# A change to a kernel

A Trainium2 kernel in raw Bass. Each change is traced through the code before it is run; then its result is given, and at the end why.

## The inputs

From the reference program:

~~~python
D_MODEL = 1024
BATCH = 1
SEQ = 256
DEPTH = 1
N_META = 16
CONV_CH = D_MODEL
CONV_WIDTH = 31
RET_HEADS = 4
RET_DK = 256
RET_DV = 512
RET_CHUNK = 128
ROPE_BASE = 10000.0
COLS_CONV = 2 * CONV_CH
COLS_Q = RET_HEADS * RET_DK
COLS_K = RET_HEADS * RET_DK
COLS_V = RET_HEADS * RET_DV
COLS_G = RET_HEADS * RET_DV
COLS_GATE = 2 * D_MODEL
PROJ_COLS = COLS_CONV + COLS_Q + COLS_K + COLS_V + COLS_G + COLS_GATE
N_EXPERTS = 32
TOP_K = 4
D_EXPERT = D_MODEL
SWIGLU_LIMIT = 7.0
SWIGLU_ALPHA = 1.702
EXPERT_BLOCK = 128
EPS = 1e-5
kernel_name = "hybrid_conv_retention_moe_block"
_drawn_inputs = setup_inputs
def setup_inputs(seed: int = 0) -> dict:
    key = jax.random.key(seed)
    ks = jax.random.split(key, 24)
    f32 = jnp.float32
    nrm = lambda k, shape, scale: jax.random.normal(k, shape, f32) * scale
    gain = lambda k, shape: 1.0 + 0.02 * jax.random.normal(k, shape, f32)
    return {
        "x": jax.random.normal(ks[0], (BATCH, SEQ, D_MODEL), f32),
        "meta_tokens": nrm(ks[1], (N_META, D_MODEL), 1.0),
        "norm_mix_w": gain(ks[2], (DEPTH, D_MODEL)),
        "w_in": nrm(ks[3], (DEPTH, D_MODEL, PROJ_COLS), D_MODEL ** -0.5),
        "conv_dw_w": nrm(ks[4], (DEPTH, CONV_WIDTH, CONV_CH), CONV_WIDTH ** -0.5),
        "conv_dw_b": nrm(ks[5], (DEPTH, CONV_CH), 0.02),
        "conv_ln_w": gain(ks[6], (DEPTH, CONV_CH)),
        "conv_ln_b": nrm(ks[7], (DEPTH, CONV_CH), 0.02),
        "w_conv_out": nrm(ks[8], (DEPTH, CONV_CH, D_MODEL), CONV_CH ** -0.5),
        "b_conv_out": nrm(ks[9], (DEPTH, D_MODEL), 0.02),
        "ret_gn_w": gain(ks[10], (DEPTH, RET_HEADS * RET_DV)),
        "w_ret_out": nrm(ks[11], (DEPTH, RET_HEADS * RET_DV, D_MODEL), (RET_HEADS * RET_DV) ** -0.5),
        "w_mix_out": nrm(ks[12], (DEPTH, D_MODEL, D_MODEL), D_MODEL ** -0.5),
        "norm_ffn_w": gain(ks[13], (DEPTH, D_MODEL)),
        "w_router": nrm(ks[14], (DEPTH, D_MODEL, N_EXPERTS), D_MODEL ** -0.5),
        "b_router": nrm(ks[15], (DEPTH, N_EXPERTS), 0.01),
        "w_gate_up": nrm(ks[16], (DEPTH, N_EXPERTS, D_MODEL, 2 * D_EXPERT), D_MODEL ** -0.5),
        "b_gate_up": nrm(ks[17], (DEPTH, N_EXPERTS, 2 * D_EXPERT), 0.02),
        "w_down": nrm(ks[18], (DEPTH, N_EXPERTS, D_EXPERT, D_MODEL), D_EXPERT ** -0.5),
        "b_down": nrm(ks[19], (DEPTH, N_EXPERTS, D_MODEL), 0.02),
        "norm_final_w": gain(ks[20], (D_MODEL,)),
    }
def setup_inputs(seed=0):
    import zlib
    import numpy as np
    out = dict(_drawn_inputs(seed))
    spreads = {}
    factors = {'b_gate_up': 5.497, 'b_down': 6.367, 'norm_final_w': 2.958}
    for name, (base, spread) in spreads.items():
        noise = np.random.default_rng([zlib.crc32(name.encode()), seed]).standard_normal(out[name].shape)
        drawn = base * np.exp(spread * noise) if base else spread * noise
        out[name] = __import__('jax').numpy.asarray(drawn.astype(out[name].dtype))
    for name, factor in factors.items():
        out[name] = (out[name] * factor).astype(out[name].dtype)
    return out
~~~

## The kernel

This version passes the check below. Parts that the changes do not touch are left out, as marked.

~~~python
from contextlib import ExitStack
import concourse.bass as bass
from concourse import mybir
F32 = mybir.dt.float32
I32 = mybir.dt.int32
U32 = mybir.dt.uint32
R32 = mybir.dt.float32r
BF16 = mybir.dt.bfloat16
ALU = mybir.AluOpType
ACT = mybir.ActivationFunctionType
AX_X = mybir.AxisListType.X
P = 128
D = 1024
KC = D // P
META = 16
REAL = 256
TT = REAL // P
TALL = META + REAL
TAPS = 31
PADL = TAPS - 1 - META
HEADS = 4
DK = 256
DV = 512
VC = DV // P
UNIT = 256
HID = 512
NE = 32
TOPK = 4
SLOTS = 64
MAXB = 48
LOADS = 12
AHEAD = 4
PLACES = 16
FIXED = 28
KEPT = 24
HW = KC * UNIT // 2
HS = 4
Y3 = KC * REAL + 256
IN_RET = 8 * TAPS - 9
EPS = 1e-5
LIMIT = 7.0
ALPHA = 1.702
TAP0, LNW, LNB, BCO, GNW, FNW = 0, 256, 264, 272, 280, 296
NPAR = 304
class Chain:
    def __init__(self, eng, sem):
        self.eng, self.sem, self.base, self.n = eng, sem, 0, 0
    def did(self, ins):
        ins.then_inc(self.sem, 1)
        self.n += 1
    def wait(self, back=0):
        self.eng.wait_ge(self.sem, self.base + (self.n - back))
    def enter(self, i, per):
        self.start, self.per = self.base + self.n, per
        self.base, self.n = i * per + self.start, 0
    def leave(self, trips):
        assert self.n == self.per, (self.n, self.per)
        self.base, self.n = self.start + trips * self.per, 0
def build_block(nc, a, out):
    with ExitStack() as ctx:
        def sb(name, shape, dt=F32):
            return ctx.enter_context(nc.sbuf_tensor(name, shape, dt))
        def sem(name):
            return ctx.enter_context(nc.semaphore(name))
        pb = ctx.enter_context(nc.psum_tensor("pb", [P, 8, 512], F32))
# ... lines 66 to 87 left out
        before = sb("before", [P, P])
# ... lines 89 to 110 left out
        def pair_of(rows, n):
            views = [parts[0:rows, pair_at[0] + c * n:pair_at[0] + (c + 1) * n] for c in range(2)]
            pair_at[0] += 2 * n
            return views
# ... lines 115 to 122 left out
        at = [0]
        def tmp(*shape):
            n = 1
            for s in shape:
                n *= s
            v = flat[:, at[0]:at[0] + n]
            at[0] += n
            assert at[0] <= n_scratch
            if len(shape) == 2:
                v = v.rearrange("p (a b) -> p a b", a=shape[0])
            return v
# ... lines 134 to 171 left out
        at[0] = 3072
# ... lines 173 to 223 left out
        min_rdy, clip_rdy, sig_rdy, prod_rdy, act_rdy = (
            sem(n) for n in ("min_rdy", "clip_rdy", "sig_rdy", "prod_rdy", "act_rdy"))
        turned, at_rdy = sem("turned"), sem("at_rdy")
        down_done, y_rdy, scat_done = sem("down_done"), sem("y_rdy"), sem("scat_done")
        ght_done, gslot_rdy, hotT_rdy = sem("ght_done"), sem("gslot_rdy"), sem("hotT_rdy")
        hot_rdy, gathered, xt_rdy = sem("hot_rdy"), sem("gathered"), sem("xt_rdy")
        gh_rdy, sel_rdy, sel_used, slot_step = sem("gh_rdy"), sem("sel_rdy"), sem("sel_used"), sem("slot_step")
        zeroed, b3_step, x3_rdy, xr_rdy = sem("zeroed"), sem("b3_step"), sem("x3_rdy"), sem("xr_rdy")
# ... lines 232 to 235 left out
        def expert_src(e, of, i):
            if isinstance(e, int):
                return of[e, i, :, :]
            return of[bass.ds(e, 1), i, :, :].rearrange("o p n -> p (o n)")
        UC = D // UNIT
        U_A, U_B = 0, UC
        U_Q, U_K, U_V, U_G, U_GA, U_GB = 2 * UC, 3 * UC, 4 * UC, 6 * UC, 8 * UC, 9 * UC
        GATE0 = 2 * UC + 6 * HEADS
        RET0, CONV0 = GATE0 + 2 * UC, GATE0 + 3 * UC
        LRET, LCONV, LMIX = RET0, RET0 + 2 * UC, RET0 + 3 * UC
        def place(u):
            s = (u + 4) % 6
            return s, sum(1 for v in range(u + 1) if (v + 4) % 6 == s)
        def bank_sems(f):
            return (b_full, b_free) if f % 2 else (a_full, a_free)
        def m_raw(u, c):
            s = place(u)[0]
            return ring[:, s, :, :].rearrange("p a b -> p (a b)")[:, c * HW:(c + 1) * HW]
        def place_at(n, count=1):
            if n < 4:
                return split_w[:, n * 2 * D:(n + count) * 2 * D]
            if n < 8:
                return late_w[:, (n - 4) * 2 * D:(n - 4 + count) * 2 * D]
            first = n_scratch - 4 * D + (n - 8) * 2 * D
            return work[:, first:first + count * 2 * D]
        def kept_at(part):
            if part < 2:
                return kept[:, part * 2 * D:(part + 1) * 2 * D]
            return (cv, hw)[part - 2][:, :, :].rearrange("p a b -> p (a b)")
# ... lines 265 to 267 left out
        def _(sp):
            def load(u, src, col):
                s = place(u)[0]
                if u >= 6:
                    before_ = u - 6
                    if before_ < LMIX:
                        sp.wait_ge(m_lo, 2 * before_ + 2)
                sp.dma_start(ring[:, s, :, :].rearrange("p a b -> p (a b)"), src[col, :, :]).then_inc(landed[s], 16)
            def four(i, e):
                b = (i - 1) // 3
                of, q = ((w_dn, 0), (w_gu, 1), (w_gu, 0))[i % 3] if i else (w_gu, 0)
                x = e + (b + 1 if i % 3 == 2 else b) if i else 0
                sp.dma_start(place_at(4 * (i % 4), 4), expert_src(x, of, q)).then_inc(e_in[i % 4], 16)
            def pair_of_four(i, e, half):
                b = (i - 1) // 3
                of, q = ((w_dn, 0), (w_gu, 1), (w_gu, 0))[i % 3]
                x = e + (b + 1 if i % 3 == 2 else b)
                sp.dma_start(place_at(4 * (i % 4) + 2 * half, 2),
                             expert_src(x, of, q)[:, half * 4 * D:(half + 1) * 4 * D]).then_inc(e_in[i % 4], 16)
            def used(i):
                return 4 * i + 4
            def keep(part):
                e = (KEPT - 1) // 3
                sp.dma_start(kept_at(part), expert_src(e, w_dn, 0)[:, part * 2 * D:(part + 1) * 2 * D]).then_inc(kept_in[part], 16)
            def later_pair(n, e, of, i):
                sp.dma_start(place_at(AHEAD + n, 2), expert_src(e, of, i // 4)[:, i % 4 * 2 * D:(i % 4 + 2) * 2 * D]).then_inc(l_in[n // 2], 16)
# ... lines 294 to 298 left out
            def half_unit(c, done):
                sp.dma_start(m_raw(0, c), w_in[U_B, :, c * HW:(c + 1) * HW]).then_inc(done, 16)
# ... lines 301 to 356 left out
            for half in range(2):
                sp.wait_ge(mix_done, 6 + 2 * half)
                pair_of_four(3, 0, half)
            sp.wait_ge(xr_rdy, 2)
            sp.dma_start(nwb, a["norm_final_w"].rearrange("(o n) -> o n", o=1)[0:1, :]
                         .to_broadcast([P, D])).then_inc(nwb_in, 16)
# ... lines 363 to 365 left out
            for i in range(4, 7):
# ... lines 367 to 369 left out
                if i == 4:
                    sp.wait_ge(gathered, 1)
                    sp.wait_ge(xr_rdy, 4)
                    keep(3)
            for i in range(7, unrolled):
# ... lines 375 to 387 left out
            def reload(b, n, e, of, j):
                sp.wait_ge(w_used, LOADS * b + (FIXED * LOADS - 2 * AHEAD + n + 2))
                later_pair(n, e, of, j)
# ... lines 391 to 402 left out
            reload(rounds, 4, el, w_dn, 0)
            sp.wait_ge(w_used, LOADS * rounds + (FIXED * LOADS - 2 * AHEAD + 6 + 2))
            for i in range(2):
                sp.dma_start(place_at(AHEAD + 6 + i), expert_src(el, w_dn, 0)[:, (2 + i) * 2 * D:(3 + i) * 2 * D]).then_inc(end_in[i], 16)
# ... lines 407 to 412 left out
        def _(pool):
# ... lines 414 to 422 left out
            pool.iota(iota_s[:, :], [[1, SLOTS]], base=1, channel_multiplier=0,
                      allow_small_or_imprecise_dtypes=True).then_inc(consts, 1)
            pool.iota(iota_e[:, :], [[1, NE]], base=0, channel_multiplier=0,
                      allow_small_or_imprecise_dtypes=True).then_inc(consts, 1)
            pool.iota(iota_b[:, :], [[1, MAXB]], base=0, channel_multiplier=0,
                      allow_small_or_imprecise_dtypes=True).then_inc(consts, 1)
            pool.memset(upad[:, :, 0:PADL], 0.0).then_inc(consts, 1)
            pool.memset(sg[:, :, :], 0.0).then_inc(consts, 1)
            pool.memset(yn[:, :, :], 0.0).then_inc(yn_done, 1)
            pool.memset(stat[:, 18:20], 0.0).then_inc(rope_done, 1)
            def rsqrt(o, v, n):
                return pool.tensor_tensor(o, v, mhalf[0:v.shape[0], 0:1].to_broadcast([v.shape[0], n]), ALU.pow)
# ... lines 435 to 449 left out
            pool.wait_ge(mix_done, 2 * UC)
            pool.memset(ysb, 0.0).then_inc(y_rdy, 1)
            pool.memset(hotT, 0.0).then_inc(hotT_rdy, 1)
            pool.wait_ge(lgt, TT)
            pool.memset(hg, 0.0).then_inc(min_rdy, 1)
            pool.memset(hu, 0.0).then_inc(clip_rdy, 1)
            for t in range(TT):
                pool.wait_ge(sq_done, 7 + t)
# ... lines 458 to 461 left out
        def _(pe):
            def copyT(o, i, n):
                return pe.transpose(o, i, ident[0:n, 0:n])
            def keep_busy(n, bank):
                for _ in range(n):
                    pe.matmul(pb[:, bank, 0:P], ident[:, :], ident[:, :], start=True, stop=True, skip_group_check=True)
# ... lines 468 to 527 left out
            def turn_y(h1):
                pe.wait_ge(yn_done, 2 * h1 - 1)
                for c in range(VC):
                    for t in range(TT):
                        ins = copyT(pb[:, 4 + 3 * (c // 2), (c % 2) * REAL + t * P:(c % 2) * REAL + (t + 1) * P],
                                    yn[:, t, c * P:(c + 1) * P], P)
                    ins.then_inc(yt_done, 1)
            with pe.Fori(0, HEADS) as h:
# ... lines 536 to 565 left out
                pe.matmul(pb[:, 6, :], sM[ROW2:ROW2 + META, P:REAL], vM[ROW2:ROW2 + META, :], start=True, stop=False)
                pe.matmul(pb[:, 5, :], sA[:, 0:P], vsb[:, 0, :], start=False, stop=True).then_inc(y_done, 1)
                pe.matmul(pb[:, 6, :], sA[:, P:REAL], vsb[:, 0, :], start=False, stop=False)
                pe.wait_ge(s_done, 4 * h + 4)
                pe.matmul(pb[:, 6, :], sB[:, 0:P], vsb[:, 1, :], start=False, stop=True).then_inc(y_done, 1)
            for g in range(UC):
                split_project(2 * GATE0 + 4 * g + 1, 0, g + 17, 0, META, a_free, a_full)
# ... lines 573 to 575 left out
            def all_channels(bank, n, done):
                pe.wait_ge(csum_done, n)
                pe.matmul(pb[:, bank, 0:REAL], ones[:, :], csum, start=True, stop=True).then_inc(done, 1)
            pe.wait_ge(ylo_done, HEADS)
            for r in range(UC):
# ... lines 581 to 583 left out
                for i in range(2):
                    u = LRET + 2 * r + i
                    for c in range(2):
# ... lines 587 to 601 left out
                        if r == 2 and i == 1 and c == 0:
                            pe.wait_ge(lnd_done, 1)
                            pe.matmul(pb[:, 4, 0:REAL], ones[:, :], lnd, start=True, stop=True).then_inc(sum3, 1)
                if r == 0:
                    all_channels(5, 1, sum1)
# ... lines 607 to 627 left out
            def turn_h2(t, half):
                pe.wait_ge(h2_done, 2 * t + half + 1)
                for k in range(4 * half, 4 * half + 4):
                    ins = copyT(pb[:, 4 + 2 * t + half, (k % 4) * P:(k % 4 + 1) * P], hx[:, t, k * P:(k + 1) * P], P)
                ins.then_inc(x2t, 1)
            def router(t, half):
                pe.wait_ge(x2e, 2 * t + half + 1)
                for k in range(4 * half, 4 * half + 4):
                    ins = pe.matmul(pb[:, 4 + 2 * t, 0:NE], xn2T[:, k, t * P:(t + 1) * P], wr[:, k, :],
                                    start=(k == 0), stop=(k == KC - 1))
                if half:
                    ins.then_inc(lgt, 1)
            def gather_first(t, bank, half):
                pe.wait_ge(xf_rdy, t + 1)
                pe.wait_ge(hot_rdy, t + 1)
                for k in range(4 * half, 4 * half + 4):
                    ins = pe.matmul(pb[:, bank, k * SLOTS:(k + 1) * SLOTS], hw[:, t, k * P:(k + 1) * P], hot1[:, t, :],
                                    start=True, stop=True)
                return ins
            pe.wait_ge(a_free, 50)
            for t in range(TT):
                if t:
                    pe.wait_ge(b_free, 50)
                for n in range(UC):
                    s, use = place(LMIX + n)
                    pe.wait_ge(landed[s], 16 * use)
                    for k in range(KC):
                        if t == 0 and n == 0 and k in (0, KC - 2):
                            pe.wait_ge(merged, KC if k else KC - 2)
                        if t and n == 3 and k == KC - 2:
                            pe.wait_ge(route, 1)
                            pe.matmul(pb[:, 0, 0:NE], before[:, :], mask[:, 0, :], start=True, stop=True,
                                      skip_group_check=True).then_inc(rank_done, 1)
                        ins = pe.matmul(pb[:, 2 * t + n // 2, n % 2 * UNIT:(n % 2 + 1) * UNIT], yret[:, k, t * P:(t + 1) * P],
                                        ring[:, s, k, :], start=(k == 0), stop=(k == KC - 1))
# ... lines 663 to 675 left out
            gather_first(0, 5, 1).then_inc(first_done, 1)
            pe.matmul(pb[:, 1, 0:NE], ones[:, :], mask[:, 0, :], start=True, stop=False)
            keep_busy(3, 2)
            pe.wait_ge(route, 2)
            pe.matmul(pb[:, 1, 0:NE], before[:, :], mask[:, 1, :], start=False, stop=True).then_inc(rank_done, 1)
            pe.matmul(pb[:, 0, NE:2 * NE], ones[:, :], mask[:, 0, :], start=True, stop=False, skip_group_check=True)
            pe.matmul(pb[:, 0, NE:2 * NE], ones[:, :], mask[:, 1, :], start=False, stop=True,
                      skip_group_check=True).then_inc(rank_done, 1)
            gather_first(1, 3, 0).then_inc(first_done, 1)
            gather_first(1, 7, 1).then_inc(gathered, 1)
            def gather():
                for k in range(KC):
                    for n in range(3 * TT):
                        ins = pe.matmul(pb[:, 7, k * SLOTS:(k + 1) * SLOTS], x3[:, n % 3, n // 3, k * P:(k + 1) * P],
                                        onehot[:, n // 3, :], start=(n == 0), stop=(n == 3 * TT - 1))
                ins.then_inc(gathered, 1)
            def fixed_unit(g, j):
                def at(n):
                    i, part = 3 * j + 1 + n // 4, n % 4
                    if i == KEPT:
                        pe.wait_ge(kept_in[part], 16)
                        return kept_at(part)
                    count = 1 if i < 3 else 2 if i == 3 else i // 4 + 2
                    if i > KEPT and i % 4 == KEPT % 4:
                        count -= 1
                    pe.wait_ge(e_in[i % 4], 48 * g + 16 * count)
                    return place_at(4 * (i % 4) + part)
                return at
            def later_unit(i):
                def at(n):
                    pe.wait_ge(l_in[n // 2], 16 * i + 16)
                    return place_at(AHEAD + n)
                return at
            def last_unit(i):
                def at(n):
                    if n < 6:
                        return later_unit(i)(n)
                    pe.wait_ge(end_in[n - 6], 16)
                    return place_at(AHEAD + n)
                return at
            def first_unit(n):
                pe.wait_ge(e_in[0], 16)
                return place_at(n)
            def hidden(s, at, n0, sel, n=None, first=False):
                bank = 4 + s
                if n is not None:
                    pe.wait_ge(min_rdy, n)
                    pe.wait_ge(clip_rdy, n)
                for i in range(4):
                    if first and i == 0:
                        pe.wait_ge(xh_rdy, 1)
                    if first and i == 2:
                        pe.wait_ge(xt_rdy, 1)
                    w = at(n0 + i).rearrange("p (k n) -> p k n", k=2)
                    for k in range(2):
                        for u in range(2):
                            ins = pe.matmul(pb[u * SLOTS:(u + 1) * SLOTS, bank, :], xT[:, 2 * i + k, :],
                                            w[:, k, u * HID:(u + 1) * HID], start=(i == 0 and k == 0),
                                            stop=False, skip_group_check=True)
                    if i < 3:
                        ins.then_inc(w_used, 1)
                pe.wait_ge(sel_rdy, sel)
                for u in range(2):
                    ins = pe.matmul(pb[u * SLOTS:(u + 1) * SLOTS, bank, :], pick_e[:, :],
                                    bias3[:, u * D + s * HID:u * D + (s + 1) * HID],
                                    start=False, stop=True, skip_group_check=True)
                ins.then_inc(w_used, 1)
            def turn_act(s, n):
                pe.wait_ge(act_rdy, n)
                for c in range(4):
                    o, i = pb[:, 7, c * SLOTS:(c + 1) * SLOTS], act[:, s, c * P:(c + 1) * P]
                    if c:
                        ins = pe.transpose(o, i, ident[0:SLOTS, 0:SLOTS])
                    else:
                        pe.matmul(o, i, ident[0:SLOTS, 0:SLOTS], start=True, stop=True)
                ins.then_inc(turned, 1)
            def down(s, at, n0, i):
                w = at(n0 + i).rearrange("p (k n) -> p k n", k=2)
                for k in range(2):
                    for c in range(2):
                        ins = pe.matmul(pb[c * SLOTS:(c + 1) * SLOTS, 6, :], actT[:, s, 2 * i + k, :],
                                        w[:, k, c * HID:(c + 1) * HID], start=False,
                                        stop=(s == 1 and i == 1 and k == 1), skip_group_check=True)
                ins.then_inc(w_used, 1)
            def down_bias():
                for c in range(2):
                    ins = pe.matmul(pb[c * SLOTS:(c + 1) * SLOTS, 6, :], pick_e[:, :],
                                    bias3[:, 2 * D + c * HID:2 * D + (c + 1) * HID],
                                    start=True, stop=False, skip_group_check=True)
                ins.then_inc(sel_used, 1)
            def turn_gates():
                for t in range(TT):
                    for c in range(2):
                        ins = pe.matmul(pb[c * SLOTS:(c + 1) * SLOTS, 4, t * P:(t + 1) * P], gatehot[:, t, :], ident[:, :],
                                        start=True, stop=True, skip_group_check=True)
                ins.then_inc(ght_done, 1)
            def add_residual():
                for t in range(TT):
                    for c in range(2):
                        pe.matmul(pb[:, 2 * t + c, :], ident[:, :], hx[:, t, c * 512:(c + 1) * 512],
                                  start=False, stop=False, skip_group_check=True)
            def scatter(start=False, stop=False):
                for t in range(TT):
                    for c in range(2):
                        rows = slice(c * SLOTS, (c + 1) * SLOTS)
                        ins = pe.matmul(pb[:, 2 * t + c, :], hotT[rows, t * P:(t + 1) * P], ysb[rows, :],
                                        start=start, stop=stop, skip_group_check=True)
                    if stop:
                        ins.then_inc(acc_done, 1)
                return ins
            pe.wait_ge(b3_step, 6)
            pe.wait_ge(zeroed, 1)
            hidden(0, first_unit, 0, 1, first=True)
            pe.wait_ge(table_done, 4)
            rounds = pe.value_load(nblocks[0:1, 0:1], min_val=NE - 1 - FIXED, max_val=MAXB - 2 - FIXED)
            last = pe.value_load(nblocks[0:1, 1:2], min_val=NE - 1, max_val=MAXB - 2)
            def first_half(b, at, more, first=False):
                if not more:
                    pe.wait_ge(hotT_rdy, b + 1)
                    pe.wait_ge(y_rdy, b + 1)
                    scatter().then_inc(scat_done, 1)
                hidden(1, at, 0, b + 1, 2 * b + 1)
                if more:
                    pe.wait_ge(hot_rdy, 2 * b + 4)
                    if first:
                        pe.wait_ge(xr_rdy, 4)
                    gather()
                if more:
                    pe.wait_ge(hotT_rdy, b + 1)
                    pe.wait_ge(y_rdy, b + 1)
                    scatter(start=first).then_inc(scat_done, 1)
                pe.wait_ge(min_rdy, 2 * b + 2)
                pe.wait_ge(clip_rdy, 2 * b + 2)
                pe.wait_ge(gh_rdy, 2 * b + 2)
                turn_gates()
                if more:
                    pe.wait_ge(xt_rdy, b + 2)
                turn_act(0, 2 * b + 1)
                down_bias()
            def second_half(b, at, n0):
                pe.wait_ge(at_rdy, 2 * b + 1)
                down(0, at, n0, 0)
                turn_act(1, 2 * b + 2)
                down(0, at, n0, 1)
                pe.wait_ge(at_rdy, 2 * b + 2)
                down(1, at, n0 + 2, 0)
                down(1, at, n0 + 2, 1)
            def whole(b, at, first=False):
                first_half(b, at, True, first)
                pe.wait_ge(gslot_rdy, b + 1)
                hidden(0, at, 4, b + 2, 2 * b + 2)
                second_half(b, at, 8)
            for j in range(8):
                whole(j, fixed_unit(0, j), first=(j == 0))
            with pe.Fori(0, FIXED // 4 - 2) as g:
                for j in range(4):
                    whole(4 * g + (8 + j), fixed_unit(g, 8 + j))
            add_residual()
            with pe.Fori(0, rounds) as i:
                whole(i + FIXED, later_unit(i))
            first_half(last, last_unit(rounds), False)
            second_half(last, last_unit(rounds), 4)
            pe.wait_ge(hotT_rdy, last + 2)
            pe.wait_ge(y_rdy, last + 2)
            scatter(stop=True)
        @block.scalar
        def _(sc):
            sc.wait_ge(consts, 4)
            sc.activation(stat[:, 20:21], mhalf[:, :], ACT.Square)
            for t in range(3):
                rows_ = META if t == 2 else P
                if t == 2:
                    sc.wait_ge(meta_in, 16)
                else:
                    sc.wait_ge(x_in[t], 16)
                if t:
                    sc.wait_ge(sq_done, t)
                sc.activation(junk1[0:rows_, :], hm[0:META, :] if t == 2 else hx[:, t, :], ACT.Square,
                              accum_out=stat[0:rows_, t:t + 1]).then_inc(sq_done, 1)
            def bias_part(rows):
                sc.activation(bias3[rows, :], brows[rows, :], ACT.Copy).then_inc(b3_step, 1)
            def high(u, c):
                s, use = place(u)
                if u == 0:
                    sc.wait_ge(landed[s] if c else begun, 16)
                elif c == 0:
                    sc.wait_ge(landed[s], 16 * use)
                if u >= 2:
                    if c == 0:
                        sc.wait_ge(m_used, u - 1)
                    elif u < RET0 + 2:
                        sc.wait_ge(bank_sems(u)[0], 2 * (u // 2))
                    elif u < LCONV + 2 and u % 2 == 0:
                        sc.wait_ge(r_used, (u - RET0) // 2)
# ... lines 870 to 873 left out
            def tokens_high(t):
                if t < 2:
                    src = pb[:, 4 + 2 * t:6 + 2 * t, :].rearrange("p b (k n) -> p (b k) n", n=P)
                    dst = nhi[:, :, META + t * P:META + (t + 1) * P]
                else:
                    src = pb[:, 2, 0:KC * META].rearrange("p (k n) -> p k n", n=META)
                    dst = nhi[:, :, 0:META]
                sc.activation(dst, src, ACT.Copy).then_inc(colse, 1)
# ... lines 882 to 901 left out
            def y_high(h):
                sc.wait_ge(rt_done, 4 * (h + 2))
                sc.activation(yhi[h], rT[:, (h + 1) * VC:(h + 2) * VC, :], ACT.Copy).then_inc(yhi_done, 1)
# ... lines 905 to 983 left out
            def evacuate(t, half):
                sc.wait_ge(x2t, 2 * t + half + 1)
                sc.activation(xn2T[:, 4 * half:4 * half + 4, t * P:(t + 1) * P],
                              pb[:, 4 + 2 * t + half, :].rearrange("p (k n) -> p k n", n=P), ACT.Copy).then_inc(x2e, 1)
            def square_half(half):
                sc.wait_ge(h2_done, 3 + half)
                sc.wait_ge(sq_done, 4 + half)
                sc.activation(junk2[:, 512:1024], hx[:, 1, half * 512:(half + 1) * 512], ACT.Square,
                              accum_out=stat[:, 2 - half:3 - half]).then_inc(sq_done, 1)
            def normalize(t):
                sc.wait_ge(pow_done, 4 + t)
                sc.wait_ge(h2_done, 2 * t + 2)
                sc.activation(hw[:, t, :], hx[:, t, :], ACT.Copy, scale=stat[:, 6 + t:7 + t]).then_inc(xf_rdy, 1)
            def first_part(t):
                sc.wait_ge(xf_rdy, t + 1)
                sc.activation(x3[:, 0, t, :], hw[:, t, :], ACT.Copy).then_inc(x3_rdy, 1)
            def second_part(t, of):
                sc.wait_ge(xr_rdy, 2 * t + 1)
                sc.activation(x3[:, 1, t, :], of, ACT.Copy).then_inc(x3_rdy, 1)
            evacuate(0, 0)
# ... lines 1004 to 1011 left out
            normalize(1)
            first_part(1)
            for t in range(TT):
                sc.wait_ge(shift_done, t + 1)
                sc.activation(gate4[:, t, :], gate4[:, t, :], ACT.Exp, accum_out=stat[:, 10 + t:11 + t]).then_inc(exp_done, 1)
            second_part(1, hw[:, 1, :])
            sc.wait_ge(table_done, 4)
            last = sc.value_load(nblocks[0:1, 1:2], min_val=NE - 1, max_val=MAXB - 2)
            def sigmoid(n):
                sc.wait_ge(min_rdy, n + 1)
                sc.activation(sig, hg, ACT.Sigmoid, scale=ALPHA).then_inc(sig_rdy, 1)
            def act_turned(s, n):
                sc.wait_ge(turned, n)
                sc.activation(actT[:, s, :, :], pb[:, 7, 0:4 * SLOTS].rearrange("p (c n) -> p c n", n=SLOTS),
                              ACT.Copy).then_inc(at_rdy, 1)
            def slot_gates(b):
                sc.wait_ge(ght_done, b + 1)
                sc.wait_ge(hotT_rdy, b + 1)
                sc.activation(gates, pb[:, 4, 0:REAL], ACT.Copy, accum_out=gslot).then_inc(gslot_rdy, 1)
            def weigh(b, used):
                sc.wait_ge(w_used, used)
                sc.wait_ge(scat_done, b + 1)
                sc.wait_ge(gslot_rdy, b + 1)
                sc.activation(ysb, pb[:, 6, :], ACT.Copy, scale=gslot).then_inc(y_rdy, 1)
            sigmoid(1)
            with sc.Fori(0, last) as b:
                sc.activation(stat[:, 20:21], mhalf[:, :], ACT.Sigmoid)
                sigmoid(2 * b + 2)
                slot_gates(b)
                act_turned(0, 2 * b + 1)
                act_turned(1, 2 * b + 2)
                sigmoid(2 * b + 3)
                weigh(b, LOADS * b + 16)
            sigmoid(2 * last + 2)
            slot_gates(last)
            act_turned(0, 2 * last + 1)
            act_turned(1, 2 * last + 2)
            weigh(last, LOADS * last + 12)
            for t in range(TT):
                sc.wait_ge(acc_done, t + 1)
                if t:
                    sc.wait_ge(sq_done, 6 + t)
                sc.activation(junk2, pb[:, 2 * t:2 * t + 2, :].rearrange("p a b -> p (a b)"), ACT.Square,
                              accum_out=stat[:, t:t + 1]).then_inc(sq_done, 1)
            sc.wait_ge(weighed, 1)
            sc.wait_ge(pow_done, 6)
            sc.activation(osb[:, 0, :], hw[:, 0, :], ACT.Copy, scale=stat[:, 6:7]).then_inc(out_rdy[0], 1)
        @block.vector
        def _(dve):
            def variance(t, rows, n):
                dve.wait_ge(sq_done, n)
                dve.tensor_scalar(stat[0:rows, 3 + t:4 + t], stat[0:rows, t:t + 1], 1.0 / D, EPS, ALU.mult,
                                  ALU.add).then_inc(vr_done, 1)
            dve.memset(bias3[3 * NE:P, :], 0.0).then_inc(zeroed, 1)
            for c in (22, 23):
                dve.memset(stat[:, c:c + 1], 0.0).then_inc(a_free, 1)
            dve.wait_ge(wmb_done, 1)
            for t in range(3):
                rows = META if t == 2 else P
                dve.wait_ge(pow_done, t + 1)
                dve.scalar_tensor_tensor(out=xn[0:rows, t, :], in0=wmb[0:rows, :], scalar=stat[0:rows, 6 + t:7 + t],
                                         in1=hm[0:META, :] if t == 2 else hx[:, t, :], op0=ALU.mult, op1=ALU.mult).then_inc(xn_done, 1)
            def low(u, c):
                dve.wait_ge(m_hi, 2 * u + c + 1)
                dve.tensor_tensor(wlo[:, 2 * (u % 2) + c, :], m_raw(u, c), whi[:, 2 * (u % 2) + c, :].bitcast(F32),
                                  ALU.subtract).then_inc(m_lo, 1)
            low(0, 0)
            for t in range(3):
                dve.wait_ge(colse, t + 1)
                if t < 2:
# ... lines 1082 to 1094 left out
            def gated_input(i):
                for j in range(2):
                    dve.wait_ge(b_full, 2 * i + (1 + j))
                    dve.wait_ge(a_free, 2 * i + (3 + j))
                    dve.tensor_tensor(upad[:, 2 * i + j, PADL:PADL + TALL], pb[:, 2 + j, 0:TALL],
                                      sigb[:, j, :], ALU.mult).then_inc(b_free, 1)
            def convolve(first, last):
                for q in range(first, last):
                    i, w, j = q // (2 * TAPS), q % (2 * TAPS) // 2, q % 2
                    u, acc = upad[:, 2 * i + j, w:w + REAL], cacc[:, j, :]
# ... lines 1105 to 1128 left out
            def gate_y(h):
                h1 = h + 2
                dve.wait_ge(a_free, 6 * h1 + 4)
                dve.wait_ge(b_free, 6 * h1 + 4)
                for c in range(VC):
                    dve.wait_ge(yt_done, 4 * h1 - (2 if c < 2 else 0))
                    w = par[:, GNW + h * VC + c:GNW + h * VC + c + 1]
                    dve.scalar_tensor_tensor(out=rT[:, (h + 1) * VC + c, :],
                                             in0=pb[:, 4 + 3 * (c // 2), (c % 2) * REAL:(c % 2 + 1) * REAL], scalar=w,
                                             in1=sg[:, c, :], op0=ALU.mult, op1=ALU.mult).then_inc(rt_done, 1)
            def decayed(h):
                dve.wait_ge(sc_done, 3 * h + 2)
                dve.tensor_tensor(sA, pb[:, 7, 0:REAL], decay[:, h, 0:REAL], ALU.mult).then_inc(s_done, 1)
                for r, n in ((0, 0), (ROW2, P)):
                    dve.tensor_tensor(sM[r:r + META, n:n + P], pb[0:META, 7, REAL + n:REAL + n + P],
                                      decay[0:META, h, META + n:META + n + P], ALU.mult).then_inc(s_done, 1)
            def decayed_late(h):
                dve.wait_ge(sc_done, 3 * h + 3)
                dve.tensor_tensor(sB, pb[:, 4, 0:P], decay[:, h, 0:P], ALU.mult).then_inc(s_done, 1)
# ... lines 1148 to 1162 left out
            def group_norm(h):
                dve.wait_ge(gp_done, h + 1)
                for t in range(TT):
                    dve.tensor_scalar(yn[:, t, :], pb[:, 5 + t, :], bmv[:, t, 0:1], stat[:, 18 + t:19 + t],
                                      ALU.subtract, ALU.mult).then_inc(yn_done, 1)
# ... lines 1168 to 1184 left out
            def y_low(h):
                dve.wait_ge(yhi_done, h + 1)
                part = slice((h + 1) * VC, (h + 2) * VC)
                dve.tensor_tensor(ylo[:, part, :], rT[:, part, :], yhi[h].bitcast(F32), ALU.subtract).then_inc(ylo_done, 1)
# ... lines 1189 to 1241 left out
            def gated_ret(r):
                f = RET0 + r
                full, free = bank_sems(f)
                dve.wait_ge(b_free, 2 * GATE0 // 2 + 2 * r + 4)
                for j in range(2):
                    dve.wait_ge(full, 2 * (f // 2) + 1 + j)
                    dve.tensor_tensor(yret[:, 2 * r + j, :], pb[:, 2 * (f % 2) + j, 0:REAL], sgb[:, 2 * r + j, :],
                                      ALU.mult).then_inc(free, 1)
            def ret_lows(r):
                for u in (LRET + 2 * r + 2, LRET + 2 * r + 3):
                    low(u, 0)
                    low(u, 1)
            def add_channels(src, tmp, n):
                dve.tensor_tensor(tmp[:, 0:4, :], src[:, 0:4, :], src[:, 4:8, :], ALU.add).then_inc(csum_step, 1)
                dve.wait_ge(csum_step, 2 * n - 1)
                dve.tensor_tensor(tmp[:, 4:6, :], tmp[:, 0:2, :], tmp[:, 2:4, :], ALU.add).then_inc(csum_step, 1)
                dve.wait_ge(csum_step, 2 * n)
                dve.tensor_tensor(csum, tmp[:, 4, :], tmp[:, 5, :], ALU.add).then_inc(csum_done, 1)
# ... lines 1260 to 1324 left out
            def residual(t, half):
                part = slice(half * 512, (half + 1) * 512)
                dve.wait_ge(mix_done, 4 * t + 2 * half + 2)
                dve.tensor_tensor(hx[:, t, part], hx[:, t, part], pb[:, 2 * t + half, :], ALU.add).then_inc(h2_done, 1)
            def weigh_router():
                col = par[:, FNW:FNW + KC].rearrange("p (k o) -> p k o", o=1).to_broadcast([P, KC, NE])
                dve.tensor_tensor(wr, wr, col, ALU.mult).then_inc(wr_rdy, 1)
            rt = Chain(dve, route_step)
            def do(ins):
                rt.did(ins)
                rt.wait()
# ... lines 1336 to 1350 left out
            def settle(t):
                dve.wait_ge(rank_done, t + 1)
                do(dve.scalar_tensor_tensor(out=slot[:, t, :], in0=pb[:, t, 0:NE], scalar=1.0, in1=mask[:, t, :],
                                            op0=ALU.add, op1=ALU.mult))
                dve.tensor_scalar(hot1[:, t, :], iota_s[:, :], slot[:, t, 0:1], None, ALU.is_equal).then_inc(hot_rdy, 1)
            def rest_of(t, to, parts):
                dve.wait_ge(x3_rdy, parts)
                dve.tensor_tensor(to, hw[:, t, :], x3[:, 0, t, :], ALU.subtract).then_inc(xr_rdy, 1)
            def third_part(t, of, parts):
                dve.wait_ge(x3_rdy, parts)
                dve.wait_ge(xr_rdy, 2 * t + 1)
                dve.tensor_tensor(x3[:, 2, t, :], of, x3[:, 1, t, :], ALU.subtract).then_inc(xr_rdy, 1)
            def shift(t):
                dve.tensor_scalar(gate4[:, t, :], top[:, t, 0:TOPK], top[:, t, 0:1], None,
                                  ALU.subtract).then_inc(shift_done, 1)
# ... lines 1366 to 1411 left out
            def pick_rows(b):
                col = tabf[:, b:b + 1] if isinstance(b, int) else tabf[:, bass.ds(b, 1)]
                dve.tensor_scalar(pick_e[:, :], eid[:, :], col, None, ALU.is_equal).then_inc(sel_rdy, 1)
            def fnw(k0, k1):
                return par[:, FNW + k0:FNW + k1].rearrange("p (k o) -> p k o", o=1).to_broadcast([P, k1 - k0, SLOTS])
            def tokens(n):
                dve.wait_ge(gathered, n)
                dve.tensor_tensor(xT, pb[:, 7, :].rearrange("p (k n) -> p k n", n=SLOTS), fnw(0, KC), ALU.mult).then_inc(xt_rdy, 1)
            dve.wait_ge(eid_in, 16)
            pick_rows(0)
# ... lines 1422 to 1424 left out
            for half in range(2):
# ... lines 1426 to 1432 left out
                dve.wait_ge(half_done, 3 + half)
                dve.tensor_tensor(part, part, fnw(4 * half, 4 * half + 4), ALU.mult).then_inc(xt_rdy if half else xh_rdy, 1)
            rest_of(1, hw[:, 1, :], 3)
            further_blocks()
# ... lines 1437 to 1444 left out
            dve.wait_ge(table_done, 4)
            last = dve.value_load(nblocks[0:1, 1:2], min_val=NE - 1, max_val=MAXB - 2)
            def gate_rows(n, e):
                first = isinstance(e, int)
                for t in range(TT):
                    dve.tensor_scalar(gatehot[:, t, :], iota_s[:, :], slot[:, t, e:e + 1] if first else slotc[:, t:t + 1],
                                      gdense[:, t, e:e + 1] if first else gdense[:, t, bass.ds(e, 1)],
                                      ALU.is_equal, ALU.mult).then_inc(gh_rdy, 1)
                dve.wait_ge(gh_rdy, 2 * n + 2)
            def next_rows(n, e):
                if isinstance(e, int):
                    here, ahead = slot[:, :, e:e + 1], off[:, n:n + 1]
                else:
                    here, ahead = slot[:, :, bass.ds(e, 1)], off[:, bass.ds(n, 1)]
                dve.tensor_scalar(slotc[:, :].rearrange("p (t o) -> p t o", o=1), here, ahead, None,
                                  ALU.subtract).then_inc(slot_step, 1)
                dve.wait_ge(slot_step, n)
                for t in range(TT):
                    dve.tensor_scalar(onehot[:, t, :], iota_s[:, :], slotc[:, t:t + 1], None,
                                      ALU.is_equal).then_inc(hot_rdy, 1)
            def activate(s, n, used):
                dve.wait_ge(w_used, used)
                if not isinstance(n, int):
                    dve.wait_ge(act_rdy, n - 1)
                elif n == 1:
                    dve.wait_ge(min_rdy, 1)
                    dve.wait_ge(clip_rdy, 1)
                dve.tensor_scalar(hg, pb[0:SLOTS, 4 + s, :], LIMIT, None, ALU.min).then_inc(min_rdy, 1)
                dve.tensor_scalar(hu, pb[SLOTS:P, 4 + s, :], -LIMIT, LIMIT, ALU.max, ALU.min).then_inc(clip_rdy, 1)
                dve.wait_ge(sig_rdy, n)
                dve.tensor_tensor(sig, sig, hg, ALU.mult).then_inc(prod_rdy, 1)
                dve.wait_ge(clip_rdy, n + 1)
                dve.wait_ge(prod_rdy, n)
                dve.scalar_tensor_tensor(out=act[:, s, :], in0=hu, scalar=1.0, in1=sig, op0=ALU.add,
                                         op1=ALU.mult).then_inc(act_rdy, 1)
            def slots_hot(b):
                dve.wait_ge(gslot_rdy, b + 1)
                dve.tensor_scalar(hotT, gates, 0.0, None, ALU.is_gt).then_inc(hotT_rdy, 1)
            gate_rows(0, 0)
            next_rows(1, 1)
            activate(0, 1, 4)
            with dve.Fori(0, last) as b:
                e1 = dve.value_load(table[0:1, bass.ds(b + 2, 1)], min_val=0, max_val=NE - 1)
                e2 = dve.value_load(table[0:1, bass.ds(b + 3, 1)], min_val=0, max_val=NE - 1)
                activate(1, 2 * b + 2, LOADS * b + 8)
                tokens(b + 2)
                dve.wait_ge(sel_used, b + 1)
                pick_rows(b + 1)
                slots_hot(b)
                gate_rows(b + 1, e1)
                next_rows(b + 2, e2)
                activate(0, 2 * b + 3, LOADS * b + 12)
            activate(1, 2 * last + 2, LOADS * last + 8)
            slots_hot(last)
            def weigh_output(t):
                dve.wait_ge(sq_done, 7 + t)
                dve.tensor_tensor(hw[:, t, :], pb[:, 2 * t:2 * t + 2, :].rearrange("p a b -> p (a b)"), nwb,
                                  ALU.mult).then_inc(weighed, 1)
            dve.wait_ge(nwb_in, 16)
            weigh_output(0)
            weigh_output(1)
            dve.wait_ge(weighed, 2)
            dve.wait_ge(pow_done, 7)
            dve.tensor_scalar(osb[:, 1, :], hw[:, 1, :], stat[:, 7:8], None, ALU.mult).then_inc(out_rdy[1], 1)
NAMES = ["x", "meta_tokens", "norm_mix_w", "w_in", "conv_dw_w", "conv_dw_b", "conv_ln_w", "conv_ln_b", "w_conv_out",
         "b_conv_out", "ret_gn_w", "w_ret_out", "w_mix_out", "norm_ffn_w", "w_router", "b_router", "w_gate_up",
         "b_gate_up", "w_down", "b_down", "norm_final_w"]
def shape_tables():
    import numpy as np
    f = np.float32
    inv = (f(10000.0) ** (-np.arange(0, DK, 2, dtype=f) / f(DK))).astype(f)
    ang = (inv[:, None] * np.arange(TALL, dtype=f)[None, :]).astype(f)
    lg = np.log1p(-np.exp2(-5.0 - np.arange(HEADS)))
    n = np.arange(TALL)[None, :] - np.arange(P)[:, None]
    dec = np.where(n[:, None, :] >= 0, np.exp(lg[None, :, None] * np.maximum(n, 0)[:, None, :]), 0.0) * DK ** -0.5
    rows = np.arange(P)
    eid = np.where(rows < 3 * NE, rows % NE, -1).astype(f)[:, None].repeat(SLOTS, 1)
    return {"eid": np.ascontiguousarray(eid), "cos": np.cos(ang).astype(f), "sin": np.sin(ang).astype(f), "decay": np.ascontiguousarray(dec.astype(f))}
def expert_units(w_gate_up, w_down):
    gu = w_gate_up[0].reshape(NE, 8, P, 2, 2, HID).transpose(0, 4, 2, 1, 3, 5).reshape(NE, 2, P, 8 * D)
    dn = w_down[0].reshape(NE, 8, P, D).transpose(0, 2, 1, 3).reshape(NE, 1, P, 8 * D)
    return {"w_gate_up": gu, "w_down": dn}
def mixer_units(w):
    n = w.shape[2] // UNIT
    return w[0].reshape(-1, KC, P, n, UNIT).transpose(0, 3, 2, 1, 4).reshape(-1, P, KC * UNIT)
def kernel(**inputs):
    import numpy as np
    import concourse.bacc as bacc
    from concourse.bass_utils import run_bass_kernel_spmd as run
    nc = bacc.Bacc("TRN2", target_bir_lowering=False, num_devices=1, dynamic_dma_scratch_size=1024)
    arrays, aps = {}, {}
    tables = shape_tables()
# ... lines 1537 to 1539 left out
    for name in dict.fromkeys(NAMES + list(tables)):
        arr = np.ascontiguousarray(tables[name] if name in tables else inputs[name])
        arrays[f"in_{name}"] = arr
        aps[name] = nc.dram_tensor(f"in_{name}", arr.shape, mybir.dt.from_np(arr.dtype), kind="ExternalInput").ap()
    out = nc.dram_tensor("out_0", (1, REAL, D), F32, kind="ExternalOutput").ap()
# ... lines 1545 to 1547 left out
~~~

## The check

Each version is built for the chip and then run in the instruction-level simulator with its race detector on. The run must end, and the outputs must be finite and agree with the reference within bounds. A version can fail by a data race, a semaphore race, a deadlock, NaN or inf, wrong values, a read of memory that it has not written, or a refusal by the build. The simulator fills memory that was never written with NaN and refuses most reads of bytes that still belong to an earlier tile.

## Change 1, to the kernel above

~~~diff
--- before.py
+++ after.py
@@ -789,29 +789,33 @@
             pe.wait_ge(table_done, 4)
             rounds = pe.value_load(nblocks[0:1, 0:1], min_val=NE - 1 - FIXED, max_val=MAXB - 2 - FIXED)
             last = pe.value_load(nblocks[0:1, 1:2], min_val=NE - 1, max_val=MAXB - 2)
-            def first_half(b, at, more, first=False):
-                if not more:
-                    pe.wait_ge(hotT_rdy, b + 1)
-                    pe.wait_ge(y_rdy, b + 1)
-                    scatter().then_inc(scat_done, 1)
+            def first_half(b, at, first=False):
                 hidden(1, at, 0, b + 1, 2 * b + 1)
-                if more:
-                    pe.wait_ge(hot_rdy, 2 * b + 4)
-                    if first:
-                        pe.wait_ge(xr_rdy, 4)
-                    gather()
-                if more:
-                    pe.wait_ge(hotT_rdy, b + 1)
-                    pe.wait_ge(y_rdy, b + 1)
-                    scatter(start=first).then_inc(scat_done, 1)
+                pe.wait_ge(hot_rdy, 2 * b + 4)
+                if first:
+                    pe.wait_ge(xr_rdy, 4)
+                gather()
+                pe.wait_ge(hotT_rdy, b + 1)
+                pe.wait_ge(y_rdy, b + 1)
+                scatter(start=first).then_inc(scat_done, 1)
                 pe.wait_ge(min_rdy, 2 * b + 2)
                 pe.wait_ge(clip_rdy, 2 * b + 2)
                 pe.wait_ge(gh_rdy, 2 * b + 2)
                 turn_gates()
-                if more:
-                    pe.wait_ge(xt_rdy, b + 2)
+                pe.wait_ge(xt_rdy, b + 2)
                 turn_act(0, 2 * b + 1)
                 down_bias()
+            def last_half(b, at):
+                pe.wait_ge(hotT_rdy, b + 1)
+                pe.wait_ge(y_rdy, b + 1)
+                scatter().then_inc(scat_done, 1)
+                pe.wait_ge(min_rdy, 2 * b + 1)
+                pe.wait_ge(clip_rdy, 2 * b + 1)
+                pe.wait_ge(gh_rdy, 2 * b + 2)
+                turn_gates()
+                turn_act(0, 2 * b + 1)
+                down_bias()
+                hidden(1, at, 0, b + 1, 2 * b + 1)
             def second_half(b, at, n0):
                 pe.wait_ge(at_rdy, 2 * b + 1)
                 down(0, at, n0, 0)
@@ -821,7 +825,7 @@
                 down(1, at, n0 + 2, 0)
                 down(1, at, n0 + 2, 1)
             def whole(b, at, first=False):
-                first_half(b, at, True, first)
+                first_half(b, at, first)
                 pe.wait_ge(gslot_rdy, b + 1)
                 hidden(0, at, 4, b + 2, 2 * b + 2)
                 second_half(b, at, 8)
@@ -833,7 +837,7 @@
             add_residual()
             with pe.Fori(0, rounds) as i:
                 whole(i + FIXED, later_unit(i))
-            first_half(last, last_unit(rounds), False)
+            last_half(last, last_unit(rounds))
             second_half(last, last_unit(rounds), 4)
             pe.wait_ge(hotT_rdy, last + 2)
             pe.wait_ge(y_rdy, last + 2)
@@ -1042,9 +1046,9 @@
                 act_turned(1, 2 * b + 2)
                 sigmoid(2 * b + 3)
                 weigh(b, LOADS * b + 16)
-            sigmoid(2 * last + 2)
             slot_gates(last)
             act_turned(0, 2 * last + 1)
+            sigmoid(2 * last + 2)
             act_turned(1, 2 * last + 2)
             weigh(last, LOADS * last + 12)
             for t in range(TT):
@@ -1494,8 +1498,8 @@
                 gate_rows(b + 1, e1)
                 next_rows(b + 2, e2)
                 activate(0, 2 * b + 3, LOADS * b + 12)
+            slots_hot(last)
             activate(1, 2 * last + 2, LOADS * last + 8)
-            slots_hot(last)
             def weigh_output(t):
                 dve.wait_ge(sq_done, 7 + t)
                 dve.tensor_tensor(hw[:, t, :], pb[:, 2 * t:2 * t + 2, :].rearrange("p a b -> p (a b)"), nwb,
~~~

### Trace

1. The diff by hunk.
- PE `first_half`: the `more` flag goes, and the body keeps the order for blocks that have a successor.
- PE new `last_half`: scatter (banks 0-3, `scat_done`), waits on `min_rdy` and `clip_rdy` at `2 * b + 1` and `gh_rdy`, `turn_gates` (bank 4, `ght_done`), `turn_act` (bank 7, `turned`), `down_bias` (bank 6, `sel_used`), then `hidden(1, ...)` (bank 5, `w_used`).
- PE `whole`: argument list only; the final call now calls `last_half`.
- ACT tail: `sigmoid(2 * last + 2)` moves behind `slot_gates(last)` and `act_turned(0, ...)`.
- DVE tail: `slots_hot(last)` moves ahead of `activate(1, 2 * last + 2, ...)`.

2. `first_half` with `more` true was hidden, hot_rdy wait, optional xr_rdy wait, gather, hotT_rdy and y_rdy waits, scatter, the min, clip and gh waits, turn_gates, xt_rdy wait, turn_act, down_bias. The new body has the same lines in the same order, so blocks 0 to last-1 are unchanged.

3. Does the tail deadlock? PE first needs `hotT_rdy` at last+1: the Pool memset gives 1 and `slots_hot(0..last-1)` gives last more. `y_rdy` at last+1 comes from the Pool memset plus `weigh(0..last-1)`. `weigh(last-1)` waits `w_used` at 12(last-1)+16 = 12last+4. PE has issued 4 at the start and 12 per block, which is 12last+4, so this is met.

4. Next, `gh_rdy` 2last+2 comes from `gate_rows(last)` in DVE trip last-1. PE turns the gates, so `ght_done` reaches last+1. ACT `slot_gates(last)` then gives `gslot_rdy` last+1, which lets DVE `slots_hot(last)` run. PE `turn_act(0, 2*last+1)` needs `act_rdy` 2last+1, from `activate(0, 2*last+1)`. That needs `sigmoid(2*last+1)`, which is inside ACT's last trip. No edge points forward here.

5. `hidden(1)` raises `w_used` by 4 to 12last+8, the value DVE's `activate(1, ...)` waits for. That raises `min_rdy` to 2last+3, which the moved `sigmoid(2*last+2)` needs. ACT reaches it after `act_turned(0)`, whose `turned` 2last+1 was given before `hidden(1)`. `second_half` adds 2 down units for s=0 and 2 for s=1, giving 12last+12, the count in `weigh(last, ...)`. For any last, such as 31, the counts are 380 and 384. The chain ends.

6. Does the earlier `sel_used` let `pick_e` be rewritten while `hidden(1)` still reads it? `dve.wait_ge(sel_used, b + 1)` runs only for b up to last-1, needing at most last. No `pick_rows` follows the loop. `down_bias` reads `pick_e` for block last, and the preceding `hidden(0, at, 4, b + 2, ...)` had already waited `sel_rdy` last+1. Both uses are closed.

7. Bank 6: `down_bias` starts a new group there while `weigh(last-1)` must have finished reading. `pe.wait_ge(y_rdy, b + 1)` at last+1 is that completion. The open group in bank 6 shares no bank with `hidden(1)` in bank 5, so its start flag clears nothing of it.

8. Bank 7: `turn_act(0)` overwrites what `act_turned(1, 2*last)` read. Its `at_rdy` 2last was waited on in the previous `second_half`. Bank 5: the last reader is `activate(1, 2*last)`, whose min and clip give 2last+1, exactly what `hidden(1, ..., 2 * b + 1)` waits for.

9. SBUF: `slots_hot(last)` writes `hotT`, which the scatter reads. `gslot_rdy` last+1 follows `ght_done` from a matmul issued after the scatter, and the Trainium skill's TensorE page states that MATMULs complete in program order. `gslot` is read by `weigh(last-1)` and rewritten by `slot_gates(last)`; PE's `y_rdy` wait before `turn_gates` orders this. `gates` is rewritten only after `hotT_rdy` last+1. `sig` is rewritten after `min_rdy` 2last+3, and that DVE min follows its wait on `act_rdy` 2last+1, the end of the last `sig` read. These close.

10. Bank 4: who reads it before `turn_gates` overwrites columns 0-255 on partitions 0-127? `hidden(0)` for block last filled it. `activate(0, 2*last+1)` reads it by `hg, pb[0:SLOTS, 4 + s, :]` and `hu, pb[SLOTS:P, 4 + s, :]`. Pool's memsets give 1 to each semaphore and activation n raises each to n+1, so these reads finish at `min_rdy` = 2last+2 and `clip_rdy` = 2last+2. `last_half` waits only for 2last+1 of each, the counts of the activation before. With last = 31 it waits for 63, while the bank 4 reads end at 64. `first_half` still waits for `2 * b + 2`.

11. Does another wait cover the missing count? For min, yes: `sigmoid(2*b+3)` in trip last-1 waits `min_rdy` 2last+2, and `weigh(last-1)` follows it on ACT's FIFO queue. `y_rdy` last+1 therefore implies the `hg` read is done.

12. For clip, the same path carries nothing. `sigmoid` waits on `min_rdy` only; `weigh` waits on `w_used`, `scat_done`, `gslot_rdy`; none comes from the later clip instruction. `hotT_rdy` last+1 and `gh_rdy` 2last+2 are raised in DVE trip last-1 before `activate(0, 2*last+1)`. PE's newest `act_rdy` wait is 2last. `turn_act(0)` would cover clip with `act_rdy` 2last+1, but it stands after `turn_gates`.

13. So the DVE read of `pb[64:128, 4, 0:512]` and the PE write of `pb[64:128, 4, 0:256]` have no ordering between them. The Trainium skill's PSUM page says that a TensorE write and a VectorE read on one bank and quadrant at once raise a collision. In time the clip follows right behind the min, while PE sits behind sigmoid, weigh and the scatter, so values would likely come out right; the missing order remains for the race detector.

14. Weighing: counts, deadlock, banks 5 to 7 and SBUF reuse all close. The one open place is the final block's `turn_gates` against the `hu` clip read in bank 4, since the clip wait is one activation too low. The forecast is a data race on PSUM bank 4, with a pass possible only if the detector judges by the actual timing.

Verdict before the run: it fails with a data race (chance of passing: 12 in 100).

### Result

The version failed with a data race.

~~~text
PsumBankConflict: PSUM bank conflict (core 0): PE WRITE(pb) and the earlier DVE READ(pb) both use PSUM bank 4, partitions 64-95, and nothing orders them: the earlier instruction is DVE instruction #1096 and engine PE is only synchronized with DVE instructions through #1095.
Prior Instruction I-6592 : DVE TensorScalarPtr out=[dt.float32@work_set+768:[[23584, 64], [1, 512]]] in=[dt.float32@pb_set+264192:[[4096, 64], [1, 512]], -7, 7] op0=AluOpType.max reverse0=False op1=AluOpType.min reverse1=False apply_transpose=False is_tensor_scalar_addr=False is_scalar_tensor_tensor=False is_tensor_tensor_scan=False negate_second_output=False  update:S[clip_rdy]++1
Current Instruction I-4594 :  PE Matmult out=[dt.float32@pb_set+264192:[[4096, 64], [1, 128]]] in=[dt.float32@ident_set:[[128, 128], [1, 128]], dt.float32@work_set:[[23584, 128], [1, 64]]] start_tensor_calc=True stop_tensor_calc=True tile_size=(128, 64) tile_position=(0, 64) 
~~~

## Trying a fix

Steps 10 to 13 found this fault: PE's `turn_gates` write to bank 4, partitions 64-95, against DVE instruction #1096, the `hu` read that raises `clip_rdy`. PE is synchronized only through #1095, the `hg` read. The repair raises both waits in `last_half` to `2 * b + 2`, as `first_half` has them.

~~~diff
--- before.py
+++ after.py
@@ -810,6 +810,6 @@
                 pe.wait_ge(y_rdy, b + 1)
                 scatter().then_inc(scat_done, 1)
-                pe.wait_ge(min_rdy, 2 * b + 1)
-                pe.wait_ge(clip_rdy, 2 * b + 1)
+                pe.wait_ge(min_rdy, 2 * b + 2)
+                pe.wait_ge(clip_rdy, 2 * b + 2)
                 pe.wait_ge(gh_rdy, 2 * b + 2)
                 turn_gates()
~~~

`activate(0, 2 * last + 1)` raises both semaphores to 2last+2 in DVE's last trip, before anything that waits for `turn_gates`, so no deadlock arises. The waits then cover both bank 4 reads. `hidden(1)` keeps its own lower counts for bank 5. The remaining risk is a second fault in the reordered tail, such as a reuse of `hg`, `gates` or `hotT`; the counts for these appear to close, so a pass is likely. Chance of passing: 88 in 100.

The patched version passed the check.

The passing run confirms that the race on bank 4 is gone and that no second fault shows in the reordered tail; the patched version was not run on a chip. The patch cures the fault and keeps the change's reordering. Only the clip wait adds a missing order, since step 11 shows the min read already covered. It gives up only the overlap of `turn_gates` with that clip. The two waits were not tested apart.

## Why change 1 failed

The rule is from the Trainium skill's PSUM page: a TensorE write and a VectorE read must be kept apart by bank and quadrant, since an overlap raises an error and can spoil the read.

Before the change, the tail's waits for `2 * b + 2` before `turn_gates` protected these lines.

Whether the two overlap on a chip is not run; sigmoid, weigh and scatter likely delay PE past the clip.

The trace in hindsight. The forecast was right. Step 10 decided it, and steps 11 and 12 separated the covered min read from the uncovered clip read. Recounting gives `w_used` 12last+4, 12last+8 and 12last+12, so 380 and 384 for last = 31, as step 5 has it. The result settles step 14's doubt about a detector that judges by timing: the report rests on missing order. The pass of the patched version agrees with step 14 that the other counts, banks and buffers close. Step 13's view that values likely come out right stays not run.

To carry over. When a matmul group is moved ahead of another and the waits move with it, recount each wait against the last reader of the bank the moved write now meets, for every instruction of that reader: a path that covers the min read need not cover the clip issued right after it.
